# A change to a kernel

A Trainium2 kernel in Tile. Each change is traced through the code before it is run; then its result is given, and at the end why.

## The inputs

From the reference program:

~~~python
D_MODEL = 2048
BATCH = 1
SEQ = 512
DEPTH = 1
D_SSM = D_MODEL // 2
SSM_GROUP = 16
N_SSM_GROUPS = D_SSM // SSM_GROUP
SSM_STATE = 64
D_ATT = D_MODEL - D_SSM
N_HEADS = 16
N_KV_HEADS = 4
HEAD_DIM = D_ATT // N_HEADS
GQA = N_HEADS // N_KV_HEADS
KV_DIM = N_KV_HEADS * HEAD_DIM
ROT_DIM = HEAD_DIM // 4
ROPE_THETA = 500000.0
CMP_BLOCK = 32
CMP_STRIDE = 16
CMP_HIDDEN = 2 * HEAD_DIM
SEL_BLOCK = 64
N_SELECT = 16
WINDOW = 512
Q_BLOCK = 128
D_FF = 5632
CONV_WIDTH = 3
NORM_EPS = 1e-6
NEG_BIG = -1e30
DT_MIN = 1e-3
DT_MAX = 1e-1
IN_SPLITS = (D_SSM, D_ATT, KV_DIM, KV_DIM, KV_DIM, KV_DIM, KV_DIM, KV_DIM, 3 * N_HEADS)
D_IN = sum(IN_SPLITS)
kernel_name = 'hymba_s5_nsa_convffn_block'
_first_inputs = setup_inputs
_narrow_inputs = setup_inputs
~~~

The reference program's inputs, by name, type and shape:

~~~text
x: float32 [1, 512, 2048]
c: float32 [1, 2048]
w_ada: float32 [1, 2048, 12288]
b_ada: float32 [1, 12288]
g_mix_norm: float32 [1, 2048]
w_in: float32 [1, 2048, 3632]
lam_re: float32 [1, 64, 64]
lam_im: float32 [1, 64, 64]
log_dt: float32 [1, 64]
b_re: float32 [1, 64, 64, 16]
b_im: float32 [1, 64, 64, 16]
c_re: float32 [1, 64, 16, 64]
c_im: float32 [1, 64, 16, 64]
d_skip: float32 [1, 64, 16]
w_glu: float32 [1, 1024, 1024]
b_glu: float32 [1, 1024]
pe_k: float32 [1, 32, 64]
w1_k: float32 [1, 2048, 128]
w2_k: float32 [1, 128, 64]
pe_v: float32 [1, 32, 64]
w1_v: float32 [1, 2048, 128]
w2_v: float32 [1, 128, 64]
g_ssm_out: float32 [1, 1024]
g_nsa_out: float32 [1, 1024]
w_out: float32 [1, 2048, 2048]
g_ffn_norm: float32 [1, 2048]
w_up: float32 [1, 2048, 11264]
conv_w: float32 [1, 3, 11264]
conv_b: float32 [1, 11264]
w_down: float32 [1, 5632, 2048]
g_final: float32 [2048]
~~~

## The kernel

This version passes the check below. Parts that the changes do not touch are left out, as marked.

~~~python
import math
from contextlib import ExitStack
import numpy as np
import concourse.bass as bass
import concourse.tile as tile
from concourse import mybir
from concourse._compat import with_exitstack
F32 = mybir.dt.float32
F32R = mybir.dt.float32r
I32 = mybir.dt.int32
AF = mybir.ActivationFunctionType
ALU = mybir.AluOpType
PSUM = bass.MemoryType.PSUM
DRAM = bass.MemoryType.DRAM
P = 128
D = 2048
S = 512
KT = D // P
D_HALF = 1024
D_FF = 5632
NFF = D_FF // P
HD = 64
NCMP = 31
ROT = 16
EPS = 1e-6
BIG = 1e30
MAGIC = 12582912.0
LN2_HI = 0.693145751953125
LN2_LO = 1.42860682030941723212e-6
PI2_A = 6.28125
PI2_B = float(np.float32(np.round((2 * math.pi - PI2_A) * 2**19) / 2**19))
PI2_C = 2 * math.pi - PI2_A - PI2_B
V_BADA, V_GMIX, V_GFFN, V_GFIN, V_GSSM, V_GNSA, V_BGLU = 0, 96, 112, 128, 144, 152, 160
NV = 168
C_ID, C_T31, C_INVD, C_INVH, C_INVH4, C_SGN, C_NSGN, C_GRP, C_CHN, C_COS, C_SIN = (
    0, 192, 193, 194, 195, 196, 197, 198, 206, 334, 846)
NC_ = 1358
ADA = [2, 2, 3, 3, 2, 2, 3, 3, 2, 2, 2, 3, 2, 2, 2, 3]
CVB = 3
M_K, M_C = 0, 512
NM = 640
class Held:
    def __init__(self, engine, hold):
        self.engine, self.hold = engine, hold
    def __getattr__(self, name):
        def issue(*args, **kw):
            i = getattr(self.engine, name)(*args, **kw)
            self.hold(i)
            return i
        return issue
class Block:
    def __init__(self, ctx, tc, a):
        self.ctx, self.tc, self.a = ctx, tc, a
        self.nc = tc.nc
        self.V, self.A, self.T = tc.nc.vector, tc.nc.scalar, tc.nc.tensor
    def split(self, src, hi, lo, scale=None):
        if scale is None:
            return self.A.copy(hi, src), self.V.tensor_sub(lo, src, hi.bitcast(F32))
        else:
            self.A.activation(hi, src, AF.Copy, scale=scale)
            self.V.scalar_tensor_tensor(lo, src, scale, hi.bitcast(F32), op0=ALU.mult, op1=ALU.subtract)
    def weights(self, src, out=None, first=None):
        res = []
        with self.tc.high_priority():
            raw = self.wp.tile([P, 2048], F32, name="wr", bufs=2)
            self.nc.sync.dma_start(raw, src)
            for h in range(2):
                if out is None:
                    hi = self.wp.tile([P, 8, P], F32R, name="wh", bufs=2)
                    lo = self.wp.tile([P, 8, P], F32R, name="wl", bufs=2)
# ... lines 71 to 77 left out
    def mm3(self, ps, w, x, start, stop):
        (wh, wl), (xh, xl) = w, x
        self.T.matmul(ps, wh, xh, start=start, stop=False)
        self.T.matmul(ps, wh, xl, start=False, stop=False)
        self.T.matmul(ps, wl, xh, start=False, stop=stop)
    def ada(self, sec, kt, out, pool=None, bufs=None, late=False):
        if pool is None:
            t = self.wp.tile([P, 2048], F32, name="wr", bufs=2)
        else:
            t = pool.tile([P, 2048], F32, name="adw", bufs=bufs)
        if out.shape[-1] == 2:
# ... lines 89 to 94 left out
            return load
        load = (self.nc.gpsimd if sec == 4 and not late and kt > 1 else self.nc.sync).dma_start(t, self.a["wada"][sec, kt])
        if late:
            self.after([load], self.heads)
# ... lines 99 to 101 left out
    def after(self, insts, first):
        for i in insts:
            self.tc.add_manual_dep(i.ins, first.ins.name, mybir.DependencyInfo(
                mybir.DependencyClass.NoSync, mybir.DependencyReason.DATA), reason="order")
    def vec(self, i, n=1):
        return self.vecs[:, i:i + n]
    def cst(self, i, n=1):
        return self.cons[:, i:i + n]
    def rms(self, acc, inv_col, ps_pool, tag, bufs, n=4):
        p1 = ps_pool.tile([P, 4, P], F32, name=tag, bufs=bufs).rearrange("p a b -> p (a b)")
        for j in range(n):
            self.T.matmul(p1[:, j:j + 1], acc[:, P * j:P * j + P], self.cst(inv_col), start=True, stop=True)
        v = self.cp.tile([P, 4], F32, name="rms_v", bufs=2)
        self.rms_eps = self.V.tensor_scalar(v[:, 0:n], p1[:, 0:n], EPS, None, op0=ALU.add)
        r = self.cp.tile([P, 4], F32, name="rms_r", bufs=2)
        self.rms_pow = self.nc.gpsimd.tensor_tensor(r[:, 0:n], v[:, 0:n], self.mhalf.to_broadcast([P, n]), op=ALU.pow)
        p2 = ps_pool.tile([P, 4, P], F32, name=tag, bufs=bufs).rearrange("p a b -> p (a b)")
# ... lines 119 to 122 left out
    def setup(self):
        nc, tc, a, ctx = self.nc, self.tc, self.a, self.ctx
        self.cp = ctx.enter_context(tc.tile_pool(name="cp", bufs=1))
        self.wp = ctx.enter_context(tc.tile_pool(name="wp", bufs=1))
        self.dp = ctx.enter_context(tc.tile_pool(name="dp", bufs=1, space=DRAM))
        cp = self.cp
        self.vecs = cp.tile([P, 176], F32, name="vecs")[:, 0:NV]
        self.cons = cp.tile([P, 336], F32, name="cons")
        self.ident = self.cons[:, C_ID:C_ID + P]
        self.mhalf = cp.tile([P, 16], F32, name="mhalf")[:, 0:1]
        nc.vector.memset(self.mhalf, -0.5)
        self.mod = cp.tile([P, 6, KT], F32, name="mod")
        self.mad = cp.tile([P, 6, KT], F32, name="mad")
        d = self.dp
        self.u_d = d.tile([8, 8, P, 64], F32, name="u_d")
        self.z_d = d.tile([8, P, 8, 64], F32, name="z_d")
        self.k_s = d.tile([8, 16, 15 * P], F32, name="k_s")
        self.qk_d = d.tile([3, HD * 8, 2, S], F32, name="qk_d")
        self.c_d = d.tile([2, 2 * P, S], F32, name="c_d")
        self.sh_d = d.tile([1, D], F32, name="sh_d")
        self.x_d = d.tile([P, KT, S], F32, name="x_d")
        self.x2_d = d.tile([P, KT, S], F32, name="x2_d")
        self.a_d = d.tile([P, NFF, S], F32, name="a_d")
        self.v_d = d.tile([4, P, S], F32, name="v_d")
    def late(self, pool):
        nc = self.nc
        self.gates = pool.tile([P, 4, 48], F32, name="gates")
        self.kch = pool.tile([P, 4, 32], F32R, name="kch")
        self.kcl = pool.tile([P, 4, 32], F32R, name="kcl")
        self.vc = pool.tile([64, 4, 2, HD], F32R, name="vc")
        for t in (self.kch, self.kcl, self.vc):
            nc.gpsimd.memset(t.bitcast(F32), 0.0)
    def slices(self, src, kt):
        raw = self.wp.tile([P, 2080], F32, name="wr", bufs=2)[:, 0:1024].rearrange("p (k m) -> p k m", m=P)
        wh = self.wp.tile([P, 8, P], F32R, name="wh", bufs=2)
        wl = self.wp.tile([P, 8, P], F32R, name="wl", bufs=2)
        n = 8 if kt else 2
        for k in range(0, 8, n):
            x = slice(k, k + n)
            self.nc.sync.dma_start(raw[:, x], src[kt].rearrange("p (k m) -> p k m", m=P)[:, x])
            self.split(raw[:, x], wh[:, x], wl[:, x])
        return wh, wl
    def phase_a(self, hh, hl, tab, ps):
        nc, tc, a, V, A, T = self.nc, self.tc, self.a, self.V, self.A, self.T
        m, b = self.mod, self.mad
        with ExitStack() as st:
            pa = st.enter_context(tc.tile_pool(name="pa", bufs=1))
            pw = st.enter_context(tc.tile_pool(name="pw", bufs=1, side="right"))
            xq = [pa.tile([P, 4, S], F32, name=f"x{q}") for q in range(4)]
            xt = [xq[k // 4][:, k % 4] for k in range(KT)]
            rb = pa.tile([P, S], F32, name="rb")
# ... lines 174 to 183 left out
            acc = pa.tile([P, S], F32, name="acc")
            us = []
            with tc.tile_pool(name="s5p", bufs=1) as pp:
                pu = [ps.tile([P, S], F32, name="b", bufs=8) for _ in range(8)]
                for kt in range(KT):
                    asc = pa.tile([P, 2], F32, name="asc", bufs=4)
# ... lines 190 to 205 left out
                    if kt % 4 == 1:
                        sq = pw.tile([P, 2048], F32, name="adw", bufs=3).rearrange("p (a s) -> p a s", a=4)
# ... lines 208 to 214 left out
                    for i in range(8):
                        self.mm3(pu[i], (wh[:, i], wl[:, i]), (hh[kt], hl[kt]), kt == 0, kt == KT - 1)
                        if kt == KT - 1:
                            with tc.high_priority():
                                us.append(tab.tile([P, 8, 64], F32, name=f"hl{8 + i}"))
# ... lines 220 to 224 left out
            pk = [ps.tile([P, S], F32, name="b", bufs=8) for _ in range(8)]
            for kt in range(KT):
                ash = pa.tile([P, 1], F32, name="ash", bufs=4)
# ... lines 228 to 230 left out
                if kt >= 8:
                    hl[kt] = tab.tile([P, S], F32R, name=f"hl{kt}")
# ... lines 233 to 235 left out
                if kt == 4:
                    self.rot = tab.tile([P, 2, S], F32, name="rot")
                    nc.sync.dma_start(self.rot.rearrange("p a s -> p (a s)"), a["cons"][:, C_COS:])
                if kt == 1:
                    zero = pa.tile([P, 112], F32, name="zero")
# ... lines 241 to 252 left out
            def tmp(n):
                return pw.tile([P, 2048], F32, name="adw", bufs=3)[:, 0:S * n].rearrange("p (a s) -> p a s", s=S)
            for i in range(4):
                p = pk[i]
                if i == 0:
                    q, t = (pa.tile([P, 8, 64], F32, name="modt", bufs=2).rearrange("p a b -> p (a b)")
# ... lines 259 to 267 left out
    def modulate(self, x, gain, shift, rb, hi, lo, pool, t=None):
        if t is None:
            t = pool.tile([P, 8, 64], F32, name="modt", bufs=2).rearrange("p a b -> p (a b)")
        self.V.scalar_tensor_tensor(t, x, gain, rb, op0=ALU.mult, op1=ALU.mult)
        self.A.activation(hi, t, AF.Identity, bias=shift)
        return self.V.scalar_tensor_tensor(lo, t, shift, hi.bitcast(F32), op0=ALU.add, op1=ALU.subtract)
    def ada_rest(self, sec, kt, pool=None, bufs=2, late=False):
        acc = self.cp.tile([P, 1], F32, name="adac", bufs=4)
        self.ada(sec, kt, acc, pool, bufs, late)
        self.ada_out(sec, kt, acc)
    def ada_load(self, sec, kt, pool, bufs):
        t = pool.tile([P, 2048], F32, name="adw", bufs=bufs)
        self.nc.gpsimd.dma_start(t, self.a["wada"][sec, kt])
        return sec, kt, t
    def ada_row(self, sec, kt, t):
        acc = self.cp.tile([P, 1], F32, name="adac", bufs=4)
        self.V.scalar_tensor_tensor(t, t, 1.0, self.silc, op0=ALU.mult, op1=ALU.mult, accum_out=acc)
        self.ada_out(sec, kt, acc)
    def ada_out(self, sec, kt, acc):
        o = self.mod[:, sec, kt:kt + 1]
        if sec == 4:
            self.V.scalar_tensor_tensor(o, acc, self.vec(V_GFFN + kt), self.mad[:, sec, kt:kt + 1],
                                        op0=ALU.mult, op1=ALU.add)
        else:
            self.V.tensor_add(o, acc, self.mad[:, sec, kt:kt + 1])
    def s5_prep(self, pool, W):
        nc, tc, V = self.nc, self.tc, self.nc.gpsimd
        sgn, nsgn = self.cst(C_SGN), self.cst(C_NSGN)
        vin = W.tile([P, 3, 64], F32, name="vin")
        nc.gpsimd.dma_start(vin, self.a["s5v"])
        with tc.high_priority(-100000):
            n = [0]
            def t(shape=(P, 64), dt=F32, name=None):
                n[0] += 1
                return W.tile(list(shape), dt, name=name or f"sp{n[0]}")
            def stt(out, x, c, y, op0, op1):
                w = t(name="stt")
                V.tensor_scalar(w, x, c, None, op0=op0)
                V.tensor_tensor(out, w, y, op=op1)
# ... lines 307 to 342 left out
            def dbl(s, v):
                w, s2, v2 = t(name="dw"), t(), t()
                V.tensor_scalar(w, v, -1.0, 1.0, op0=ALU.mult, op1=ALU.add)
                stt(s2, s, 2.0, w, op0=ALU.mult, op1=ALU.mult)
                stt(v2, s, 2.0, s, op0=ALU.mult, op1=ALU.mult)
                return s2, v2
# ... lines 349 to 352 left out
            PR = pool.tile([P, 9, 64], F32, name="s5PR")
            PI = pool.tile([P, 9, 64], F32, name="s5PI")
# ... lines 355 to 358 left out
            def cmul(oR, oI, aR, aI, bR, bI, tm):
                V.tensor_mul(oR, aR, bR)
                V.tensor_mul(tm, aI, bI)
                V.tensor_sub(oR, oR, tm)
                V.tensor_mul(oI, aR, bI)
                V.tensor_mul(tm, aI, bR)
                V.tensor_add(oI, oI, tm)
            def bc(ap, m):
                return ap.unsqueeze(1).to_broadcast([P, m, 64])
            def square(m):
                cmul(PR[:, 8 - 2 * m:8 - m], PI[:, 8 - 2 * m:8 - m], PR[:, 8 - m:8], PI[:, 8 - m:8],
                     bc(PR[:, 8 - m], m), bc(PI[:, 8 - m], m), tmp[:, :m])
            square(1)
        yield
        V = Held(V, lambda i: self.after([i], self.rms_pow))
        with tc.high_priority(-100000):
# ... lines 375 to 383 left out
            fr = pool.tile([P, 64], F32, name="s5fr")
            fi = pool.tile([P, 64], F32, name="s5fi")
# ... lines 386 to 394 left out
            r8 = pool.tile([P, 64], F32, name="s5r8")
# ... lines 396 to 399 left out
            CB = pool.tile([P, 8, 64], F32, name="s5CB")
            SB = pool.tile([P, 8, 64], F32, name="s5SB")
            CA, SA = t((P, 8, 64)), t((P, 8, 64))
            CH = pool.tile([P, 4, 64], F32, name="s5CH")
            SH = pool.tile([P, 4, 64], F32, name="s5SH")
            c8 = t()
            V.tensor_scalar(c8, v8, -1.0, 1.0, op0=ALU.mult, op1=ALU.add)
            def powers(C, Sn, c, s):
                V.memset(C[:, 0], 1.0)
                V.memset(Sn[:, 0], 0.0)
                V.tensor_copy(C[:, 1], c)
                V.tensor_copy(Sn[:, 1], s)
                cmul(C[:, 2], Sn[:, 2], C[:, 1], Sn[:, 1], C[:, 1], Sn[:, 1], tmp[:, 0])
                cmul(C[:, 3], Sn[:, 3], C[:, 2], Sn[:, 2], C[:, 1], Sn[:, 1], tmp[:, 0])
                ec, es = t(), t()
                cmul(ec, es, C[:, 2], Sn[:, 2], C[:, 2], Sn[:, 2], tmp[:, 0])
                cmul(C[:, 4:8], Sn[:, 4:8], C[:, 0:4], Sn[:, 0:4], bc(ec, 4), bc(es, 4), tmp[:, :4])
                return ec, es
# ... lines 418 to 435 left out
    def s5_loads(self, o, W):
        nc, a = self.nc, self.a
        bc = W.tile([P, 2, 2, 8, 16], F32, name="s5bc", bufs=2)
        nc.sync.dma_start(bc, a["s5bc"][:, o])
        U = W.tile([P, 8, 64], F32, name="s5U", bufs=2)
        nc.sync.dma_start(U, self.u_d[o].rearrange("l (i g) j -> (l i) g j", g=8))
        return U, bc
    def s5_octet(self, o, Tb, W, ps):
        nc, V, A, T, a = self.nc, self.V, self.A, self.T, self.a
        g0 = 8 * o
        G = slice(g0, g0 + 8)
        hp = self.tc.high_priority
        U, bc = self.s5_next
        SS = W.tile([P, 8, 66], F32, name="s5SS")
        V.memset(SS[:, :, 0:1], 0.0)
        bx, cx = bc[:, 0], bc[:, 1]
        def b16(x):
            return x.unsqueeze(2).to_broadcast([P, 8, 16])
        bb = W.tile([P, 2, 8, 16], F32, name="s5bb")
        tb = W.tile([P, 2, 8, 16], F32, name="s5tb")
# ... lines 456 to 463 left out
        def kbc(tab, n):
            return tab[:, 9 - n:, G].rearrange("p k g -> p g k").unsqueeze(3).to_broadcast([P, 8, n, 16])
        def gbc(x, n):
            return x.unsqueeze(2).to_broadcast([P, 8, n, 16])
        w1 = W.tile([P, 8, 9, 16], F32, name="s5bg", bufs=3)[:, :, :8]
        tm = W.tile([P, 8, 9, 16], F32, name="s5bg", bufs=3)
# ... lines 470 to 472 left out
        TT = W.tile([P, 8, 9, 16], F32, name="s5TT", bufs=2)
        tm2 = W.tile([P, 8, 9, 16], F32, name="s5bg", bufs=3)
# ... lines 475 to 477 left out
        C = W.tile([P, 8, 8, 8], F32, name="s5C", bufs=2)
        Sn = W.tile([P, 8, 8, 8], F32, name="s5S", bufs=2)
        def ab(tab):
            return tab[:, :, G].rearrange("p a g -> p g a").unsqueeze(3).to_broadcast([P, 8, 4, 8])
        def ba(tab):
            return tab[:, :, G].rearrange("p b g -> p g b").unsqueeze(2).to_broadcast([P, 8, 4, 8])
        Ch, Sh = C[:, :, 0:4], Sn[:, :, 0:4]
        tc1 = W.tile([P, 8, 8, 8], F32, name="s5x", bufs=4)[:, :, 0:4]
# ... lines 486 to 488 left out
        tc2 = W.tile([P, 8, 8, 8], F32, name="s5x", bufs=4)[:, :, 0:4]
# ... lines 490 to 498 left out
        d0 = W.tile([P, 8, 64], F32, name="s5x", bufs=4)
        A.copy(d0, Tb["r8"][:, G].unsqueeze(2).to_broadcast([P, 8, 64]))
        V.memset(d0[:, :, 0:1], 0.0)
        W1 = W.tile([P, 8, P], F32, name="s5W1")
        with hp():
            for q in range(2):
                p = ps.tile([P, 4, P], F32, name="tp", bufs=2)
# ... lines 506 to 508 left out
        Kt = W.tile([P, 8, 9 * 16], F32, name="s5bg", bufs=3).rearrange("p a b -> p (a b)")
        Kt = Kt[:16, 0:1024].rearrange("p (g x) -> p g x", g=8)
        with hp():
            for q in range(2):
                p = ps.tile([P, 4, P], F32, name="tp", bufs=2)
# ... lines 514 to 517 left out
        dd = W.tile([16, 16, 8], F32, name="s5dd")
# ... lines 519 to 521 left out
        w3 = W.tile([P, 8, P], F32, name="s5w3")
        src = self.k_s[o]
        nc.gpsimd.dma_start(w3, bass.AP(src.tensor, src.offset, [[16, 8], [15 * P, 16], [15 * 16, 8], [1, P]]))
        bu = W.tile([P, 2], F32, name="bu", bufs=2)
        for h in range(2):
            wt = W.tile([P, 1024], F32, name="s5wt")
# ... lines 528 to 530 left out
        bg = W.tile([P, 8], F32, name="bg", bufs=2)
        V.tensor_add(bu[:, 0:1], bu[:, 0:1], bu[:, 1:2])
        V.tensor_scalar(bg, self.cst(C_GRP, 8), bu[:, 0:1], None, op0=ALU.mult)
        ub = W.tile([P, 8], F32, name="ub", bufs=2)
        with hp():
            p = ps.tile([P, S], F32, name="acc", bufs=4)
# ... lines 537 to 540 left out
        with hp():
            E = ps.tile([P, S], F32, name="acc", bufs=4)
            for g in range(8):
                T.matmul(E[:, 64 * g:64 * g + 64], W1[:, g], U[:, g], start=True, stop=True)
            E2 = W.tile([P, S], F32, name="s5x", bufs=4)
            A.copy(E2[0:64], E[64:P])
            A.copy(E2[64:P], E[0:64])
        z0 = W.tile([P, S], F32, name="s5x", bufs=4)
        z1 = W.tile([P, S], F32, name="s5x", bufs=4)
        z2 = W.tile([P, S], F32, name="s5x", bufs=4)
# ... lines 551 to 554 left out
        with hp():
            z3 = ps.tile([P, S], F32, name="acc", bufs=4)
            T.matmul(z3, self.cst(C_ID + 64, P), z2, start=True, stop=True)
        z4 = W.tile([P, S], F32, name="s5x", bufs=4)
        z5 = W.tile([P, S], F32, name="s5x", bufs=4)
# ... lines 560 to 562 left out
        with hp():
            Y = ps.tile([P, S], F32, name="acc", bufs=4)
# ... lines 565 to 568 left out
            zz = W.tile([P, 8, 64], F32, name="s5x", bufs=4)
            A.activation(zz.rearrange("p g j -> p (g j)"), Y, AF.Gelu_apprx_tanh)
            nc.gpsimd.dma_start(self.z_d[o].rearrange("(h g) l j -> l h g j", g=8), zz)
    def proj(self, i, hh, hl, ps):
        w = self.weights(self.a["wp"][i])
        p = ps.tile([P, S], F32, name="mm", bufs=2)
        for k in range(KT):
            wh, wl = w[k // 8]
            self.mm3(p, (wh[:, k % 8], wl[:, k % 8]), (hh[k], hl[k]), k == 0, k == KT - 1)
        return p
    def rope(self, p, q, t, co, si, half):
        V = self.V
        for o in range(0, P, 2 * half):
            V.tensor_mul(t[o:o + half], p[o + half:o + 2 * half], si[o + half:o + 2 * half])
            V.tensor_mul(t[o + half:o + 2 * half], p[o:o + half], si[o:o + half])
        V.tensor_mul(q, p, co)
        V.tensor_add(q, q, t)
        return q
    def spill(self, dst, q, t, scale=None):
        self.split(q, t[:, 0], t[:, 1], scale)
        self.nc.gpsimd.dma_start(dst, t.bitcast(F32))
    def phase_b1(self, hh, hl):
        nc, tc, a, V, A, T = self.nc, self.tc, self.a, self.V, self.A, self.T
        with ExitStack() as st:
            W = st.enter_context(tc.tile_pool(name="pb", bufs=1, reuse_waits="tile"))
            ps = st.enter_context(tc.tile_pool(name="psb", bufs=1, reuse_waits="tile", space=PSUM))
            SW = st.enter_context(tc.tile_pool(name="ps5", bufs=1, reuse_waits="tile"))
            self.s5_next = self.s5_loads(0, SW)
            rt = W.tile([P, 2, S], F32R, name="sp", bufs=1).bitcast(F32)
            nc.sync.dma_start(rt, a["rt"])
            nc.sync.dma_start(self.sh_d.rearrange("o (p k) -> (o p) k", k=KT), self.mod[:, 0])
            shb = self.shb = W.tile([P, D], F32, name="shb")
            self.after([nc.gpsimd.dma_start(shb, self.sh_d.to_broadcast([P, D]))], self.v_spill)
            n = 0
            def octet(n):
                if n:
                    self.s5_next = self.s5_loads(n, SW)
                self.s5_octet(n, self.Tb, SW, ps)
            for i in range(12):
# ... lines 608 to 610 left out
                with tc.high_priority():
                    if i < 4:
                        q = W.tile([P, S], F32, name="qr", bufs=2)
                        if i == 0:
                            t = W.tile([P, S], F32, name="qt")
# ... lines 616 to 624 left out
                    else:
                        g, t = divmod(i, 4)
                        if t == 0:
                            q = W.tile([P, S], F32, name="qr", bufs=2)
                            p = self.rope(p, q, W.tile([P, S], F32, name="qt"), self.rot[:, 0], self.rot[:, 1], 64)
                        t2 = W.tile([P, 2, S], F32R, name="sp", bufs=1)
# ... lines 631 to 638 left out
    def gate(self, hh, hl, W, ps):
        nc, a, V, A, T = self.nc, self.a, self.V, self.A, self.T
        wg = self.wp.tile([P, 2048], F32, name="wr", bufs=2)
        nc.sync.dma_start(wg[:, 0:1024], a["wgl"])
        gw = [self.wp.tile([P, 8, 2, 64], F32R, name="wh", bufs=2) for _ in range(2)]
# ... lines 644 to 646 left out
        p = ps.tile([P, S], F32, name="mm", bufs=2)
# ... lines 648 to 654 left out
        gs = W.tile([P, S], F32, name="qr", bufs=2)
# ... lines 656 to 658 left out
    def gate_tail(self, gs, ps):
        V, A, T = self.V, self.A, self.T
        pt = ps.tile([P, 4, 48], F32, name="tp", bufs=2)
        for t in range(4):
            T.transpose(pt[:, t], gs[:48, P * t:P * t + P], self.ident[:48, :48])
        A.activation(self.gates, pt, AF.Tanh, scale=0.5)
        V.tensor_scalar(self.gates, self.gates, 0.5, 0.5, op0=ALU.mult, op1=ALU.add)
        g0 = self.gates[:, 0].rearrange("p (h c) -> p h c", c=3)[:, :, 0]
        V.tensor_scalar(g0, g0, self.cst(C_T31), None, op0=ALU.mult)
    def compress(self, kind, W, ps):
        nc, a, V, A, T = self.nc, self.a, self.V, self.A, self.T
        w1 = []
        for i in range(2):
            w = self.wp.tile([P, 8, P], F32R, name="wl" if i else "wh", bufs=2).bitcast(F32)
            nc.sync.dma_start(w, a["w1"][kind, :, 8 * i:8 * i + 8])
            w1 += [w[:, m] for m in range(8)]
        raw = self.wp.tile([P, 2080], F32, name="wr", bufs=2)
# ... lines 676 to 680 left out
        pb = ps.tile([P, 4, P], F32, name="tp", bufs=2).rearrange("p a b -> p (a b)")
# ... lines 682 to 687 left out
        bias = W.tile([P, 1], F32, name="cbias", bufs=2)
        V.tensor_copy(bias, pb[:, 3, 32:33])
        t = W.tile([P, S], F32, name="qt")
# ... lines 691 to 694 left out
        po = ps.tile([P, 4, P], F32, name="tp", bufs=2).rearrange("p a b -> p (a b)")
# ... lines 696 to 707 left out
    def load_heads(self, h, W):
        nc = self.nc
        Q = W.tile([P, 4, S], F32R, name="Q", bufs=1)
        K = [W.tile([P, 2, 32 * (1 - b) + S], F32R, name=f"K{b}", bufs=1) for b in range(2)]
        for i, x in enumerate((self.kch, self.kcl)):
            nc.vector.tensor_copy(K[0][:, i, 0:32], x[:, h].bitcast(F32))
        Vt = self.pg.tile([P, S], F32, name="z", bufs=3).rearrange("p (t d) -> p t d", d=P)
# ... lines 715 to 722 left out
        Vs = W.tile([P, 4, 2, 2, HD], F32R, name="Vs", bufs=2)
# ... lines 724 to 726 left out
    def attention(self, yatt, first, W, ps, fillers):
# ... lines 728 to 733 left out
        for i, (h, qt) in enumerate(steps):
            if qt == 0 and h:
                kvt[h] = self.load_heads(h, W)
            cur = self.scores(h, qt, *kvt[h], W, ps)
            if prev is not None:
                self.values(*prev, yatt, W, ps)
            prev = (h, qt, kvt[h][2], *cur)
            while nf < len(fillers) - 1 and nf * sum(cost) < sum(cost[:i + 1]) * (len(fillers) - 1):
                fillers[nf]()
                nf += 1
            for j in range(sum(ADA[:i]), sum(ADA[:i + 1])):
                self.ada_rest(2 + j // 16, j % 16, late=True)
        self.values(*prev, yatt, W, ps)
        fillers[-1]()
    def scores(self, h, qt, Q, K, Vs, W, ps):
# ... lines 749 to 752 left out
        mins = W.tile([P, 12], F32, name="mins", bufs=2)
        sums = W.tile([P, 12], F32, name="sums", bufs=2)
        rs = W.tile([P, 12], F32, name="rs", bufs=2)
        Pt = [[None] * 2 for _ in range(4)]
        Pc = W.tile([P, 4, 32], F32, name="Pc", bufs=2)
        q = [Q[:, hd, P * qt:P * qt + P] for hd in range(4)]
        smc = W.tile([P, 4, 32], F32, name="smc", bufs=2)
        def softmax(hd, c, o, x, m, p):
            c += 3 * hd
            V.tensor_tensor_reduce(o, x, m, 1.0, 3e38, ALU.add, ALU.min, mins[:, c:c + 1])
            A.activation(p, o, AF.Exp, bias=mins[:, c:c + 1], scale=-1.0, accum_out=sums[:, c:c + 1])
        nc_ = 32 if qt < 3 else 0
        if not nc_:
            sc = ps.tile([P, S], F32, name="s", bufs=2)
# ... lines 767 to 772 left out
        for hd in range(4):
            for b in range(2):
                s = ps.tile([P, S], F32, name="s", bufs=2)
# ... lines 776 to 781 left out
                sm = W.tile([P, S], F32, name="sm", bufs=2)
                Pt[hd][b] = W.tile([P, S], F32, name="Pt", bufs=12)
# ... lines 784 to 792 left out
    def values(self, h, qt, Vs, Pt, Pc, yatt, W, ps):
        V, A, T = self.V, self.A, self.T
        pv = ps.tile([P, 2, 2, P], F32, name="pv", bufs=1)
        pvf = pv.rearrange("p a b q -> p (a b q)")
        tp = ps.tile([P, 4, P], F32, name="tp", bufs=3)
        for hd in range(4):
            T.transpose(tp[:32, hd], Pc[:, hd], self.ident)
        th = W.tile([64, 4, P], F32R, name="tch", bufs=1)
# ... lines 801 to 804 left out
        for kt in range(qt + 1):
            for b in range(2):
                tp = ps.tile([P, 4, P], F32, name="tp", bufs=3)
                for hd in range(4):
                    T.transpose(tp[:, hd], Pt[hd][b][:, P * kt:P * kt + P], self.ident)
                th = W.tile([P, 4, P], F32R, name="th", bufs=2)
                tl = W.tile([P, 4, P], F32R, name="tl", bufs=2)
                self.split(tp, th, tl)
                T.matmul(pvf[0:64], Vs[:, kt, b, 0], tl.rearrange("p a q -> p (a q)"), start=False, stop=False)
                T.matmul(pvf, Vs[:, kt, b].rearrange("p a d -> p (a d)"), th.rearrange("p a q -> p (a q)"),
                         start=False, stop=kt == qt and b == 1)
        sl = slice(P * qt, P * qt + P)
        lo = W.tile([P, 8, 64], F32, name="modt", bufs=2).rearrange("p a b -> p (a b)")
        lo = lo[0:64].rearrange("p (a b q) -> p a b q", a=2, b=2)
        A.copy(lo, pv[64:P])
        for i in range(2):
            V.tensor_add(yatt[64 * i:64 * i + 64, 2 * h:2 * h + 2, sl], pv[0:64, :, i], lo[:, :, i])
        if qt == 3 or h == 3 and qt == 1:
            sl = slice(P * (qt - 1) if h == 3 else 0, P * (qt + 1))
            for k in (2 * h, 2 * h + 1):
# ... lines 825 to 827 left out
    def glu(self, m, zh, zl, ps, W):
        V, A = self.V, self.A
# ... lines 830 to 832 left out
        p = ps.tile([P, S], F32, name="mm", bufs=2)
        for k in range(8):
            self.mm3(p, (wh[:, k], wl[:, k]), (zh[:, k], zl[:, k]), k == 0, k == 7)
        t = W.tile([P, S], F32, name="gt", bufs=1)
        A.activation(t, p, AF.Tanh, bias=self.bgl[:, m:m + 1], scale=0.5)
        z = self.pg.tile([P, S], F32, name="z", bufs=3)
# ... lines 839 to 843 left out
    def z_in(self, o):
        return self.z_d[o]
    def add_square(self, acc, y, first, W, tag="cv", bufs=CVB):
        if first:
            self.A.activation(acc, y, AF.Square)
        else:
            sq = W.tile([P, S], F32, name=tag, bufs=bufs)[:, 0:y.shape[-1]]
            self.A.activation(sq, y, AF.Square)
            self.V.tensor_add(acc, acc, sq)
    def group_norm(self, acc, y, n, inv_col, gv, hi, lo, ps, W):
        V, A = self.V, self.A
        rb = W.tile([P, S], F32, name="grb", bufs=1)
        A.copy(rb, self.rms(acc, inv_col, ps, "mm", 2))
        for k in range(n):
            t = W.tile([P, 8, 64], F32, name="modt", bufs=2).rearrange("p a b -> p (a b)")
            V.scalar_tensor_tensor(t, y[:, k], gv[:, k:k + 1], rb, op0=ALU.mult, op1=ALU.mult)
            self.split(t, hi[:, k], lo[:, k])
    def phase_b2(self, yatt, yh, yl, ps):
        nc, tc, a, V, A = self.nc, self.tc, self.a, self.V, self.A
        with ExitStack() as st:
            W = st.enter_context(tc.tile_pool(name="pd", bufs=1, reuse_waits="tile"))
            with tc.high_priority():
                self.msk = W.tile([P, NM], F32, name="msk")
                nc.sync.dma_start(self.msk, a["msk"])
                first = self.load_heads(0, W)
            W.tile([P, S], F32, name="sm", bufs=2)
            W.tile([P, S], F32, name="gt", bufs=1)
            W.tile([P, 8, 64], F32, name="modt", bufs=2)
            self.yssm = W.tile([P, 8, S], F32, name="yssm")
            self.bgl = W.tile([P, 8], F32, name="bgl")
            V.tensor_scalar(self.bgl, self.vec(V_BGLU, 8), 0.5, None, op0=ALU.mult)
            gsh = W.tile([P, 8], F32, name="gsh")
            V.tensor_scalar(gsh, self.vec(V_GSSM, 8), 0.5, None, op0=ALU.mult)
            for k in range(8):
                z = self.pg.tile([P, S], F32, name="z", bufs=3)
                nc.sync.dma_start(z.rearrange("p (l j) -> p l j", l=8), self.z_in(k))
                self.split(z, yh[:, k], yl[:, k])
            def wout(u):
                if u == 0:
                    self.group_norm(self.acc_ssm, self.yssm, 8, C_INVH4, gsh, yh, yl, ps, W)
                for e, p in enumerate(self.wout_pair(u, 0, yh, yl, ps)):
                    mt = 2 * u + e
                    x = self.pg.tile([P, S], F32, name="z", bufs=3)
                    nc.sync.dma_start(x, a["xT"][:, mt])
                    V.scalar_tensor_tensor(x, p, self.mod[:, 2, mt:mt + 1], x, op0=ALU.mult, op1=ALU.add)
                    nc.gpsimd.dma_start(self.x_d[:, mt], x)
# ... lines 890 to 892 left out
    def wout_pair(self, u, half, yh, yl, ps):
        w = self.weights(self.a["wout"][u // 2, half, u % 2])
        for wh, wl in w:
            p = ps.tile([P, S], F32, name="mm", bufs=2)
            for k in range(8):
                self.mm3(p, (wh[:, k], wl[:, k]), (yh[:, k], yl[:, k]), k == 0, k == 7)
            yield p
    def norm2(self, f, ps, W):
        sl = slice(256 * f, 256 * f + 256)
        self.A.copy(self.rb2[:, sl], self.rms(self.acc2[:, sl], C_INVD, ps, "tp", 3, 2))
    def phase_c(self, x2, yatt, yh, yl, W, Wa, ps):
        nc, tc, a, V, A, T = self.nc, self.tc, self.a, self.V, self.A, self.T
        Wa.tile([P, 2048], F32, name="adw", bufs=4)
        W.tile([P, S], F32, name="cv", bufs=CVB)
        W.tile([P, 8, P], F32R, name="rh", bufs=2)
        W.tile([P, 8, P], F32R, name="rl", bufs=2)
        na = sum(ADA) - 32
        rows = []
        def row():
            nonlocal na
            if na < KT:
                rows.append(self.ada_load(4, na, Wa, 4))
                na += 1
            if rows and (na == KT or len(rows) > 3):
                self.ada_row(*rows.pop(0))
        row()
        row()
        for q in range(4):
            nc.sync.dma_start(x2[q], self.x_d[:, 4 * q:4 * q + 4])
        def add(mt, p, sl):
            x = x2[mt // 4][:, mt % 4, sl]
            V.scalar_tensor_tensor(x, p, self.mod[:, 2, mt:mt + 1], x, op0=ALU.mult, op1=ALU.add)
            self.add_square(self.acc2[:, sl], x, mt == 0, W)
            nc.gpsimd.dma_start(self.x2_d[:, mt, sl], x)
        def first():
            w = self.weights(a["wout"][0, 1, 0])
            p = [ps.tile([P, S], F32, name="mm", bufs=2) for _ in range(2)]
            for f in range(2):
                sl = slice(256 * f, 256 * f + 256)
                for k in range(8):
                    y = yatt[:, k, sl]
                    V.scalar_tensor_tensor(y, y, self.vec(V_GNSA + k), self.rba[f], op0=ALU.mult, op1=ALU.mult)
                    self.split(y, yh[:, k, sl], yl[:, k, sl])
                    for e, (wh, wl) in enumerate(w):
                        self.mm3(p[e][:, sl], (wh[:, k], wl[:, k]), (yh[:, k, sl], yl[:, k, sl]), k == 0, k == 7)
            return p
        for u in range(7):
            for e, p in enumerate(self.wout_pair(u, 1, yh, yl, ps) if u else first()):
                add(2 * u + e, p, slice(0, S))
                row()
        nc.sync.dma_start(self.taps, a["taps"])
        V.tensor_scalar(self.tapn, self.taps[:, NFF:, 0:3], -1.0, None, op0=ALU.mult)
        w = self.weights(a["wout"][3, 1, 1])
        for f in range(2):
            sl = slice(256 * f, 256 * f + 256)
            for e, (wh, wl) in enumerate(w):
                p = ps.tile([P, 4, P], F32, name="tp", bufs=3).rearrange("p a b -> p (a b)")[:, sl]
                for k in range(8):
                    self.mm3(p, (wh[:, k], wl[:, k]), (yh[:, k, sl], yl[:, k, sl]), k == 0, k == 7)
                add(14 + e, p, sl)
                if f:
                    self.norm2(e, ps, W)
                    if e == 0:
                        self.eps0 = self.rms_eps
    def conv(self, p, c, W, neg=False):
        o = W.tile([P, S], F32, name="cv", bufs=CVB)
        t = self.tapn[:, c - NFF] if neg else self.taps[:, c]
        w = [t[:, j:j + 1] for j in range(3)] + [self.taps[:, c, 3:4]]
        self.A.activation(o, p, AF.Identity, bias=w[3], scale=w[2])
        self.V.scalar_tensor_tensor(o[:, 1:], p[:, :S - 1], w[1], o[:, 1:], op0=ALU.mult, op1=ALU.add)
        self.V.scalar_tensor_tensor(o[:, 2:], p[:, :S - 2], w[0], o[:, 2:], op0=ALU.mult, op1=ALU.add)
        return o
    def gated(self, m, val, gate, neg, W):
        val, gate = self.conv(val, m, W), self.conv(gate, NFF + m, W, neg)
        self.A.activation(gate, gate, AF.Silu)
        self.V.tensor_mul(val, val, gate)
        self.nc.gpsimd.dma_start(self.a_d[:, m], val)
    def phase_d(self, x2, W, st):
        tc = self.tc
        st2 = self.ctx
        with ExitStack() as sd:
            R = self.inp = st2.enter_context(tc.tile_pool(name="pr", bufs=1, reuse_waits="tile", side="right"))
            op = self.operands = {n: [R.tile([P, 8, 256], F32R, name=f"{n}{x}") for x in "hl"]
                                  for n in ("b11", "b21", "t4", "t1")}
            R = sd.enter_context(tc.tile_pool(name="pt", bufs=1, reuse_waits="tile", side="right"))
            ps = sd.enter_context(tc.tile_pool(name="psf", bufs=1, reuse_waits="tile", space=PSUM))
            for n in ("t2", "b22", "t3"):
                op[n] = [R.tile([P, 8, 256], F32R, name=f"{n}{x}") for x in "hl"]
# ... lines 981 to 984 left out
    def up_first(self, x2, W, R, ps):
        nc, tc, a, V, A = self.nc, self.tc, self.a, self.V, self.A
        op = self.operands
        def sets(c, first):
            w = [[None, None], [None, None]]
            with tc.high_priority():
                raw = []
                for e in range(2):
                    raw.append(self.wp.tile([P, 2048], F32, name="wr", bufs=2))
                    nc.sync.dma_start(raw[e], a["wup"][NFF * e + c])
                for kh in range(2):
                    for e in range(2):
                        if kh:
                            wh, wl = (self.wp.tile([P, 8, P], F32R, name=n, bufs=2) for n in ("wh", "wl"))
                        else:
                            wh, wl = (W.tile([P, 8, P], F32R, name=n, bufs=2) for n in ("rh", "rl"))
                        parts = self.split(raw[e][:, 1024 * kh:1024 * kh + 1024].rearrange("p (k m) -> p k m", m=P), wh, wl)
                        if c:
                            self.after(parts, first)
                        elif kh or e:
                            self.after(parts[1:], first)
                        w[kh][e] = wh, wl
            return w
        quarter = {(0, 0): op["b11"], (1, 0): op["b21"], (1, 1): op["b22"], (0, 1): op["t3"]}
        for c in range(2):
            w = sets(c, self.modulated if c else self.eps0)
            p = ps.tile([P, 4, 256], F32, name="sa", bufs=2)
# ... lines 1012 to 1035 left out
        op["t3"] = [R.tile([P, 8, 256], F32R, name=f"t3{x}") for x in "hl"]
        for j in range(2):
            self.split(x2[j][:, :, 256:], *(t[:, 4 * j:4 * j + 4] for t in op["t3"]))
    def load_inputs(self, n):
        r = self.inp.tile([P, 8, 256], F32R, name=f"b11{'hl'[n % 2]}").bitcast(F32).rearrange("p a s -> p (a s)")
        self.nc.sync.dma_start(r, self.a_d[:, 4 * n:4 * n + 4].rearrange("p a s -> p (a s)"))
        return r
    def split_inputs(self, n, r):
        hi, lo = (self.inp.tile([P, 8, 256], F32R, name=("b21", "t4", "t1")[n % 3] + x).rearrange("p a s -> p (a s)")
                  for x in "hl")
        for i in range(4):
            x = slice(S * i, S * i + S)
            self.split(r[:, x], hi[:, x], lo[:, x])
        return [(hi[:, S * i:S * i + S], lo[:, S * i:S * i + S]) for i in range(4)]
    def up_rest(self, ps):
        nc, tc, a, V, A = self.nc, self.tc, self.a, self.V, self.A
        op = self.operands
        with tc.tile_pool(name="pe", bufs=1, reuse_waits="tile") as W:
            turn = [0]
            def pair(src):
                turn[0] += 1
                if turn[0] % 2:
                    wh, wl = (self.wp.tile([P, 8, P], F32R, name=n, bufs=2) for n in ("wh", "wl"))
                else:
                    wh, wl = (W.tile([P, 8, P], F32R, name=n, bufs=2) for n in ("xh", "xl"))
                self.split(src.rearrange("p (k m) -> p k m", m=P), wh, wl)
                return wh, wl
            for n, d in (("e", 3), ("u", 2), ("n", 2)):
                W.tile([P, d, 256], F32, name=n, bufs=1 if n == "u" else 2)
            W.tile([P, 256], F32, name="p1", bufs=2)
            W.tile([P, S], F32, name="cv", bufs=CVB)
            for c in range(2, NFF):
                with tc.high_priority():
                    ra = self.wp.tile([P, 2048], F32, name="wr", bufs=2)
                    nc.sync.dma_start(ra, a["wup"][c])
                    rb = W.tile([P, 2048], F32, name="wq", bufs=2)
                    nc.sync.dma_start(rb, a["wup"][NFF + c])
                a11, a12, a21, a22 = (r[:, 1024 * i:1024 * i + 1024] for r in (ra, rb) for i in range(2))
                sa = ps.tile([P, 4, 256], F32, name="sa", bufs=2)
                sb = ps.tile([P, 4, 256], F32, name="sb", bufs=2)
                def product(out, src, x, add=None):
                    with tc.high_priority():
                        if add is not None:
                            V.tensor_add(src, src, add)
                        wh, wl = pair(src)
                    xh, xl = op[x]
                    for k in range(8):
                        self.mm3(out, (wh[:, k], wl[:, k]), (xh[:, k], xl[:, k]), k == 0, k == 7)
# ... lines 1084 to 1087 left out
                p1 = W.tile([P, 256], F32, name="p1", bufs=2)
# ... lines 1089 to 1099 left out
                e = W.tile([P, 3, 256], F32, name="e", bufs=2)
                u = W.tile([P, 2, 256], F32, name="u", bufs=1)
                g = W.tile([P, 2, 256], F32, name="n", bufs=2)
                def two(x):
                    return x.unsqueeze(1).to_broadcast([P, 2, 256])
# ... lines 1105 to 1109 left out
    def down(self):
        nc, tc, a, V, A = self.nc, self.tc, self.a, self.V, self.A
        with ExitStack() as st:
            ps = st.enter_context(tc.tile_pool(name="psg", bufs=1, reuse_waits="tile", space=PSUM))
            H = st.enter_context(tc.tile_pool(name="pf", bufs=1, reuse_waits="tile"))
            x2 = H.tile([P, KT, S], F32, name="x2")
            acc = H.tile([P, S], F32, name="acc2")
            def inputs(n):
                return self.split_inputs(n, self.load_inputs(n))
            def add(m, w, acts, sl, end=False, c=None, X=None):
                p = ps.tile([P, 4, P], F32, name="dn", bufs=6).rearrange("p a b -> p (a b)")[:, sl]
                n = len(acts)
                for k in range(n):
                    self.mm3(p, w(k), [x[:, sl] for x in acts[k]], k == 0, k == n - 1)
                x = x2[:, m, sl]
                gate = self.mod[:, 5, m:m + 1]
                if c == 0:
                    A.copy(x, p)
                elif c in (1, 2):
                    V.tensor_add(x, x, p)
                else:
                    if c == 3:
                        r = X.tile([P, S], F32, name="xr", bufs=4)
                        nc.sync.dma_start(r, self.x2_d[:, m])
                        V.scalar_tensor_tensor(x, x, gate, r, op0=ALU.mult, op1=ALU.add)
                    V.scalar_tensor_tensor(x, p, gate, x, op0=ALU.mult, op1=ALU.add)
                if end:
                    self.add_square(acc[:, sl], x, m == 0, H)
                    A.mul(x, x, self.vec(V_GFIN + m))
            whole = slice(0, S)
            L = ExitStack()
            X = L.enter_context(tc.tile_pool(name="pl", bufs=1, reuse_waits="tile"))
            self.silc = X.tile([P, D], F32, name="silc")
            nc.sync.dma_start(self.silc, a["cB"])
            A.activation(self.silc, self.silc, AF.Silu)
            na = 0
            for c in range(5):
                acts = inputs(2 * c) + inputs(2 * c + 1) if c else self.acts
                if c == 3:
                    L.close()
                    X = L.enter_context(tc.tile_pool(name="px", bufs=1, reuse_waits="tile"))
                for q in range(8):
                    w = self.weights(a["wdn"][c, q])
                    for e in range(2):
                        if 3 * na < 16 * c + 2 * q + e and na < KT:
                            self.ada_rest(5, na, X, 2)
                            na += 1
                        wh, wl = w[e]
                        add(2 * q + e, lambda k: (wh[:, k], wl[:, k]), acts, whole, c=c, X=X)
            L.close()
            acts = inputs(10)
            E = st.enter_context(tc.tile_pool(name="po", bufs=1, reuse_waits="tile"))
            def quad(w, e):
                wh, wl = w[e // 2]
                return lambda k: (wh[:, 4 * (e % 2) + k], wl[:, 4 * (e % 2) + k])
# ... lines 1165 to 1169 left out
            w.append(self.weights(a["wdl"][3], E.tile([P, 4, 8, P], F32R, name="wz")))
            out = E.tile([P, KT, S], F32, name="out")
            rb = [None, None]
            def norm(f):
                so = slice(256 * f, 256 * f + 256)
                rb[f] = H.tile([P, S], F32, name="cv", bufs=CVB)[:, 0:256]
                A.copy(rb[f], self.rms(acc[:, so], C_INVD, ps, "up", 2, 2))
            def final(f):
                so = slice(256 * f, 256 * f + 256)
                k0 = 0
                for n in ((2,) * 8 if not f else (2, 2, 4, 4, 2, 2)):
                    k = slice(k0, k0 + n)
                    V.tensor_mul(out[:, k, so], x2[:, k, so], rb[f].unsqueeze(1).to_broadcast([P, n, 256]))
                    nc.sync.dma_start(a["out"][:, k, so], out[:, k, so])
                    k0 += n
            for f in range(2):
                for e in range(8):
                    if f and e == 2:
                        norm(0)
                    add(8 + e, quad(w[e // 4], e % 4), acts, slice(256 * f, 256 * f + 256), True)
# ... lines 1190 to 1192 left out
    def run(self):
        tc = self.tc
        self.setup()
        self.ctx.enter_context(tc.tile_pool(name="rp", bufs=1, side="right")).tile([P, 24], F32, name="pad")
        sc = ExitStack()
        self.silc = sc.enter_context(tc.tile_pool(name="sc", bufs=1, side="right")).tile([P, D], F32, name="silc")
        lt = ExitStack()
        with tc.tile_pool(name="ph", bufs=1) as ph:
            hh, hl = map(list, zip(*[[ph.tile([P, S], F32R, name=f"h{x}{k}") for x in "hl"] for k in range(KT)]))
            with tc.tile_pool(name="psa", bufs=1, space=PSUM) as ps:
                self.phase_a(hh, hl, ph, ps)
            self.late(lt.enter_context(tc.tile_pool(name="pk", bufs=1, reuse_waits="tile", side="right")))
            self.phase_b1(hh, hl)
        ta = self.ctx.enter_context(tc.tile_pool(name="ta", bufs=1, reuse_waits="tile"))
        self.taps = ta.tile([P, 88, 4], F32, name="taps")
        self.tapn = ta.tile([P, 160], F32, name="tapn")[:, 0:3 * NFF].rearrange("p (c j) -> p c j", j=3)
        with ExitStack() as st:
            with ExitStack() as sg:
                pg = self.pg = sg.enter_context(tc.tile_pool(name="pg", bufs=1, reuse_waits="tile", side="right"))
                ps = sg.enter_context(tc.tile_pool(name="psd", bufs=1, reuse_waits="tile", space=PSUM))
                self.acc_att = pg.tile([P, S], F32, name="acc_att")
                self.acc_ssm = pg.tile([P, S], F32, name="acc_ssm")
                self.rba = [pg.tile([P, 256], F32, name=f"rba{i}") for i in range(2)]
                yatt = pg.tile([P, 8, S], F32, name="yatt")
                yh = pg.tile([P, 8, S], F32R, name="yh")
                yl = pg.tile([P, 8, S], F32R, name="yl")
                self.phase_b2(yatt, yh, yl, ps)
                px = st.enter_context(tc.tile_pool(name="px", bufs=1, reuse_waits="tile"))
                x2 = [px.tile([P, 4, S], F32, name=f"x2{q}") for q in range(4)]
                self.acc2 = px.tile([P, S], F32, name="acc2")
                self.rb2 = px.tile([P, S], F32, name="rb2")
                W = st.enter_context(tc.tile_pool(name="py", bufs=1, reuse_waits="tile"))
                with tc.tile_pool(name="pz", bufs=1, reuse_waits="tile") as Wa:
# ... lines 1226 to 1230 left out
def kernel_body(ctx: ExitStack, tc: tile.TileContext, aps: dict):
    Block(ctx, tc, aps).run()
# ... lines 1233 to 1265 left out
    def oct(x, axis=0):
        x = np.moveaxis(x, axis, 0)
        x = x.reshape(8, 8, 16, -1).transpose(0, 2, 1, 3).reshape(x.shape)
        return np.moveaxis(x, 0, axis)
    def vt(v):
        return v.reshape(-1, P).T
    def tiles(w, kt, mt):
        return cc(w.reshape(kt, P, mt, P).transpose(2, 1, 0, 3).reshape(mt, P, kt * P))
# ... lines 1274 to 1290 left out
    def heads(x, i):
        return x[:, :, 16 * i:16 * i + 16].transpose(0, 2, 1).reshape(D, P)
# ... lines 1293 to 1308 left out
    def two(x):
        return np.concatenate([x, x], 0)
    o["s5v"] = cc(np.stack([two(g["lam_re"][0].T), two(g["lam_im"][0].T),
                            np.broadcast_to(g["log_dt"][0][None, :], (P, 64))], 1))
    def ri(re, im):
        x = np.stack([np.concatenate([re, im]), np.concatenate([im, re])], 1)
        return cc(x.reshape(P, 2, 8, 8, 16).transpose(0, 2, 1, 3, 4))
# ... lines 1316 to 1329 left out
def kernel(**inputs):
# ... lines 1331 to 1334 left out
    for name, arr in _layout(inputs).items():
        arrays[f"in_{name}_dram"] = arr
        aps[name] = nc.dram_tensor(f"in_{name}_dram", arr.shape, mybir.dt.from_np(arr.dtype),
                                   kind="ExternalInput").ap()
    aps["out"] = nc.dram_tensor("out_0_dram", (P, KT, S), F32, kind="ExternalOutput").ap()
# ... lines 1340 to 1345 left out
~~~

## The check

Each version is built for the chip and then run in the instruction-level simulator with its race detector on. The run must end, and the outputs must be finite and agree with the reference within bounds. A version can fail by a data race, a semaphore race, a deadlock, NaN or inf, wrong values, a read of memory that it has not written, or a refusal by the build. The simulator fills memory that was never written with NaN and refuses most reads of bytes that still belong to an earlier tile. Tile gives a tile its slot at its first write; tiles of one tag take their slots in the order in which the code first writes them, while other ready work may be reordered; a deadlock over slots is found when the kernel is built. The race detector takes semaphore waits and drains, with what follows from them, as order. Queue order serves between TensorE's matmuls and transposes, except in the row-tile case below; on another engine it does not order a compute instruction's write after an earlier compute instruction's read, whatever the distance. It also counts as data races, when nothing orders them, two engines on one PSUM bank and 32-partition quadrant, reads included; two matmuls from different row tiles of one tiling mode into one bank and quadrant; and two Pool instructions in which different Q7 cores both read or both write the same 16 partitions, the cores being counted from each operand's start partition. A wait on an engine's compute instruction covers its earlier compute instructions. Most reads of SBUF or PSUM bytes last written under another tensor's name are refused, padding included.

## Change 1, to the kernel above

~~~diff
--- before.py
+++ after.py
@@ -35,7 +35,7 @@
 C_ID, C_T31, C_INVD, C_INVH, C_INVH4, C_SGN, C_NSGN, C_GRP, C_CHN, C_COS, C_SIN = (
     0, 192, 193, 194, 195, 196, 197, 198, 206, 334, 846)
 NC_ = 1358
-ADA = [2, 2, 3, 3, 2, 2, 3, 3, 2, 2, 2, 3, 2, 2, 2, 3]
+ADA = [2, 2, 2, 2, 2, 2, 2, 2, 2, 2, 2, 2, 2, 2, 2, 2]
 CVB = 3
 M_K, M_C = 0, 512
 NM = 640
~~~

### Trace

1. The diff has one hunk. `ADA` goes from `[2, 2, 3, 3, 2, 2, 3, 3, 2, 2, 2, 3, 2, 2, 2, 3]` to sixteen twos. It feeds the late `ada_rest` loop in `attention` and `na = sum(ADA) - 32` in `phase_c`. The buffers touched are `wr` tiles (late rows), `adw` tiles in `Wa` with four slots, `adac` accumulators, and columns of `self.mod[:, 2..4]`. No shape, PSUM bank or explicit semaphore changes.

2. Sums. The old groups are 2+2+3+3 = 10, 10, 2+2+2+3 = 9 and 9, which total 38. The new total is 32.

3. `attention` issues `for j in range(sum(ADA[:i]), sum(ADA[:i + 1]))` with `self.ada_rest(2 + j // 16, j % 16, late=True)`.
   - Trip i=0 gives j=0,1, which is section 2, columns 0 and 1.
   - Trip i=8 gives j=16,17, which is section 3, columns 0 and 1.
   - Trip i=15 gives j=30,31, which is section 3, columns 14 and 15.

   Sections 2 and 3 are complete. Before the change, j also reached 32..37, which was section 4, columns 0..5. The definition of `steps` is left out; the old index range needs sixteen trips, and a length of 16 matches four heads by four query tiles.

4. Is section 2 ready for its readers? `wout` and `add` read `self.mod[:, 2, mt:mt + 1]`. In the old code column 15 came at j=15, in trip 6 (old sums after trips 5 and 6 are 14 and 17). In the new code it comes in trip 7. The fillers that call `wout` are scheduled by hidden `cost` values. If a `wout` for a high mt were issued before its column, the read would precede the write. Old prefixes are 2,4,7,10,12,14,17 and new ones are 2,4,6,8,10,12,14,16. The filler placement is not printed, so this stays open and carries no verdict.

5. `phase_c` now starts with `na = 0` instead of 6. Each `row()` loads one row while `na < KT`, then pops one only if `rows and (na == KT or len(rows) > 3)`. Calls: two before the x2 loads, then one after each `add` in `for u in range(7)`, with two products per u (`wout_pair` yields two, `first()` returns two). That makes 2 + 14 = 16 calls.

6. The old count by hand: call 1 loads column 6, and call 10 loads column 15. Calls 4..10 pop seven rows, leaving three. Calls 11..13 pop those three under `na == KT`. All ten columns 6..15 are written, and calls 14..16 do nothing.

7. The new count by hand:
   - Calls 1, 2, 3 load columns 0, 1, 2 and pop nothing.
   - Call 4 loads column 3, the list length is 4, and column 0 is popped.
   - Call 10 loads column 9 and pops column 6.
   - Call 16 loads column 15, `na` is 16, and column 12 is popped.

   Thirteen rows are popped. Columns 13, 14 and 15 stay in `rows`.

8. Does anything drain the list afterwards? The tail of `phase_c` loads the taps and runs the last `wout` pair in halves with `add(14 + e, p, sl)` and `norm2`. It contains no `row()`. `rows` is local to the function, so nothing outside can reach it.

9. Do other writers cover `self.mod[:, 4, 13:16]`? `ada_out` writes one column per call. `ada_row` has no other printed caller, and the `ada_rest` call in `down` uses section 5. `setup` creates `self.mod` without a memset. The omitted lines 1226 to 1230 of `run` cannot see `rows`, and the old scheme covered section 4 exactly as 0..5 plus 6..15, so no further writer was needed.

10. Who reads those columns? `ada_out` folds `V_GFFN` into section 4, making it the gain of the pre-FFN norm. The modulating lines of `up_first` are left out, but a norm over all 16 K tiles needs gains 13..15. `self.mod` lies in `cp`, opened first and never reused, so the bytes have no earlier owner and hold the NaN fill. The gain multiplies x in `scalar_tensor_tensor`, NaN enters the split operands, and every up-projection sums over them.

11. Could the extra loads deadlock? At most three rows are held when a fourth is loaded, and `adw` has four slots. Each load from call 5 on reuses a slot whose `ada_row` was issued one call earlier. The last three tiles have a DMA writer and no reader, so they block nothing. This closes.

12. Forecast: the missing three gain columns are certain on every schedule. No refusal for a foreign tile applies, since `mod` owns its bytes; the fault should surface as NaN during the FFN phase. The never-written read is the cause behind it and the nearest alternative label.

Verdict before the run: it produces NaN or inf (chance of passing: 3 in 100).

### Result

The version read memory that it had not written, or went out of bounds.

~~~text
RuntimeError: Attempt to read data for sbuf tensor mod_67 (id: 9) accessed memory that's uninitialized
~~~

## Trying a fix

Steps 7 to 9 found it: `mod_67` is `self.mod`, whose section 4 columns 13 to 15 no `ada_row` writes once `na` starts at 0. The repair must pop the three leftover `rows` inside `phase_c`, where they are visible; the new `ADA` can stay.

~~~diff
--- before.py
+++ after.py
@@ -941,4 +941,6 @@
                 add(2 * u + e, p, slice(0, S))
                 row()
+        while rows:
+            self.ada_row(*rows.pop(0))
         nc.sync.dma_start(self.taps, a["taps"])
         V.tensor_scalar(self.tapn, self.taps[:, NFF:, 0:3], -1.0, None, op0=ALU.mult)
~~~

After call 16, `na` is 16 and three rows remain; the loop writes columns 13, 14 and 15 before any later phase reads them. Their `adw` tiles are already loaded into distinct slots, so no slot or space is added. The remaining risk is step 4: a `wout` filler reading section 2 too early would give the same message. With the `wout` calls likely late among the fillers, this seems unlikely. Chance of passing: 90 in 100.

The patched version passed the check.

The pass confirms that emptying `rows` inside `phase_c` cures the fault; the patched version was not run on a chip. It keeps the all-twos `ADA` whole and gives up only the interleaving of the last three `ada_row` calls with the `add` calls. Three more `row()` calls after the loop would drain the same rows. The forecast's "likely late among the fillers" guessed at left-out lines; the pass bears out only that section 2 was ready.

## Why change 1 failed

The deciding rule comes from the check: a version can fail by a read of memory that it has not written. Before the change, `na` began at 6, so ten loads ended at call 10 and calls 11 to 13 drained the last three rows. The message does not name the reader, which is likely the FFN-norm modulation in left-out lines of `up_first`. By the code, a chip would use leftover SBUF contents as three gain columns, which is real harm (not run).

The trace in hindsight. The cause was reached; the way it surfaces was not. Step 7 decided it, and its count holds, as do the old schedule in step 6 and the sums in steps 2 and 3. Step 10's "NaN enters the split operands" and step 12's "the fault should surface as NaN during the FFN phase" did not come about: the simulator refused the read before any NaN was reported. Step 12 did name the never-written read as the nearest alternative.

Step 10's reader rested on left-out lines of `up_first`, and step 3's sixteen trips were inferred, since `steps` is left out. Step 4's doubt about section 2 is settled for the check: the patched version keeps the all-twos `ADA` and the same late schedule, and it passes.

To carry over. When a table shifts work from one loop to a prefetch queue whose pops lag its loads, count the loads and the pops separately to the last call, and check that every entry whose result is read is popped before that read.
